# A change to a kernel

A Trainium2 kernel in raw Bass. Each change is traced through the code before it is run; then its result is given, and at the end why.

## The inputs

From the reference program:

~~~python
D_MODEL = 1024
BATCH = 1
SEQ = 512
DEPTH = 2
D_MIX = D_MODEL
HG_HEADS = 4
HG_DK = 128
HG_DV = 128
HG_W = HG_HEADS * HG_DV
HG_CHUNK = 64
NSA_HEADS = 8
NSA_KV_HEADS = 2
NSA_DH = 64
NSA_G = NSA_HEADS // NSA_KV_HEADS
NSA_W = NSA_HEADS * NSA_DH
KV_W = NSA_KV_HEADS * NSA_DH
CMP_BLOCK = 32
CMP_STRIDE = 16
CMP_HIDDEN = 128
SLC_BLOCK = 64
SLC_TOPK = 16
SLC_Q_BLOCK = 64
WINDOW = 512
Q_BLOCK = 128
FORCE_SCORE = 1e4
ROPE_THETA = 500000.0
ROPE_DIM = NSA_DH // 4
PLE_DIM = 256
RMS_EPS = 1e-6
IN_SPLITS = (HG_W,) * 5 + (NSA_W,) + (KV_W,) * 6 + (3 * NSA_HEADS, NSA_W)
IN_COLS = 5 * HG_W + NSA_W + 6 * KV_W + 3 * NSA_HEADS + NSA_W
N_MIXERS = 3
MEM_LEN = 256
DA_HEADS = 8
DA_HEAD_DIM = 64
DA_QBLOCK = 128
ROPE_THETA_2 = 10000.0
POOL_WINDOWS = (2, 4, 8, 16)
POOL_GROUPS = len(POOL_WINDOWS)
POOL_GROUP_DIM = D_MODEL // POOL_GROUPS
RET_HEADS = 4
RET_QK_DIM = D_MODEL // RET_HEADS
RET_V_DIM = 2 * RET_QK_DIM
RET_CHUNK = 128
XA_HEADS = 4
D_FF = 2816
LN_EPS = 1e-5
def setup_inputs(seed=0):
    out = dict(first_inputs(seed))
    for name, value in second_inputs(seed + 1).items():
        if name != "x":
            out[name + "_2"] = value
    return out
def setup_inputs(seed=0):
    import zlib
    import numpy as np
    out = dict(_drawn_inputs(seed))
    spreads = {}
    factors = {'norm_g': 2.875,
     'hgrn_onorm_g': 6.525,
     'nsa_qnorm_g': 8.0,
     'nsa_knorm_g': 8.0,
     'cmp_pe': 6.379,
     'ple_norm_g': 7.566,
     'da_lam_k_2': 2.735,
     'da_subln_g_2': 23.909,
     'pool_b_2': 4.067,
     'pool_scale_2': 25.389}
    for name, (base, spread) in spreads.items():
        noise = np.random.default_rng([zlib.crc32(name.encode()), seed]).standard_normal(out[name].shape)
        drawn = base * np.exp(spread * noise) if base else spread * noise
        out[name] = __import__('jax').numpy.asarray(drawn.astype(out[name].dtype))
    for name, factor in factors.items():
        out[name] = (out[name] * factor).astype(out[name].dtype)
    return out
~~~

## The kernel

This version passes the check below. Parts that the changes do not touch are left out, as marked.

~~~python
from contextlib import ExitStack
import numpy as np
import concourse.bass as bass
from concourse import mybir
P = 128
T = 512
TT = T // P
D = 1024
KC = D // P
DEPTH = 2
NF = 22
MEM = 256
MT = MEM // P
NH = 8
NC = 31
NPROJ = 28
# ... lines 17 to 23 left out
VG = 280
# ... lines 25 to 35 left out
NEG = -1e30
# ... lines 37 to 50 left out
CC, NCONST = columns([("mean", P), ("ident", P), ("block", P), ("e64", 32), ("e128", 32), ("rot", P)])
COUNTS = {
    "sumsq": dict(sq=KC, s2=KC - 2),
    "rms": dict(stat=1, act_stat=1, var=1, v=KC, xh=KC, xl=KC),
    "ln": dict(stat=2, act_stat=2, var=1, v=KC, xh=KC, xl=KC, hn=KC),
    "split": dict(xh=KC, xl=KC),
    "front": dict(slab=36, prod=36, took=2, ev_a=ACT_TOOK[-1], ev_v=DVE_TOOK[-1], kk=8, blocks=32, cmp_p=5, cmp_a=5,
                  cmp_v=3, lvl_k=4 * (LEVELS - 2), lvl_v=4 * LEVELS, lvl_p=4 * LEVELS, lbs=2, ax=12, hpv=4, ob=4,
                  gst=10, gsq=10, gvar=2, gact=2, grs=2, gbc=10, gused=10, rot=6, roped=6, xcos=6,
                  sil=1, ca_p=1, ca_v=2, ca_a=4, ca_t=1),
    "nsa": dict(qk=24, ex=64, mx=24, pn=24, tr=48, pt=48, pv=8, oe=4, yg=4, yh=4),
    "w_out": dict(slab=8, prod=4, took=4, r=KC // 2, sq=KC // 2, s2=KC - 2, s1=1, e2=1),
    "pg": dict(slab=8, prod=4, took=4, gates=1, r=KC, sq=KC, s2=KC - 2),
    "ffn_in": dict(slab=2 * NF, prod=NF, took=NF, hh=NF, hv=NF, hl=NF),
    "ffn_out": dict(slab=NF, prod=NF - TAIL + 4, took=4, r=KC // 2, sq=KC // 2, s2=KC - 2, s1=1, e2=1),
    "da_project": dict(slab=24, prod=16, took=2, rin=16, rcp=16, roped=16),
    "da_prep": dict(dp_v=3, dp_a=3, dp_p=1),
    "da": dict(qk=24, ex=64, mx=24, pn=32, tr=32, pt=32, pv=8, oe=8),
    "da_norm": dict(gst=8, gsq=8, gvar=1, gact=1, grs=1, gbc=8, gused=8),
    "xa_project": dict(slab=24, prod=16, took=10),
    "xa": dict(qk=16, ex=16, mx=16, pn=16, tr=16, pt=16, pv=4, oe=8),
    "xa_rest": dict(slab=8, prod=4, took=4),
    "pool": dict(slab=16, prod=12, took=6, pl=KC, plp=4, plz=KC, ple=KC, r=KC, sq=KC, s2=KC - 2),
    "split_memory": dict(msplit=2),
}
def plan():
# ... lines 77 to 91 left out
    now, stages = dict.fromkeys(sorted(keys), 0), []
    for kind, layer, which in order:
        add = dict(COUNTS[kind])
        if kind == "ln" and (layer, which) == (1, 3):
            add["xh"] = add["xl"] = add["hn"] = 0
        if kind == "ln" and (layer, which) == (1, 0):
# ... lines 98 to 100 left out
        if kind == "pg" and layer == 1:
            add["sq"] = add["s2"] = 0
        if kind == "w_out" and which == 0:
            add["s1"] = 0
        before = stages[-1]["kind"] if stages else None
        stages.append(dict(kind=kind, layer=layer, which=which, before=before, pooled=before == "pool",
# ... lines 107 to 125 left out
        self.n = start + per * trips
def flat(ap):
    return ap.rearrange("p o n -> p (o n)")
def program(nc, x_t, slabs, prm1, prm2, consts, rope, masks, cmp_tab, spread, causal, w1, pp_w, p_t,
            pool_w, mem_t, positions, out):
    f32, f32r, bf16, i32 = mybir.dt.float32, mybir.dt.float32r, mybir.dt.bfloat16, mybir.dt.int32
    A, F, AX = mybir.AluOpType, mybir.ActivationFunctionType, mybir.AxisListType.X
    stages, total = plan()
    n_slabs = total["slab"]
    assert n_slabs == slabs.shape[0] and n_slabs % 4 == 0, (n_slabs, slabs.shape)
    ctx = ExitStack()
    with ctx:
        def keep(name, shape, dt=f32):
# ... lines 139 to 144 stand in the diff
        wh = keep("wh", [P, RING, D], f32r)
        wl = keep("wl", [P, RING, D], f32r)
        cst = keep("cst", [P, NCONST])
        prm = keep("prm", [P, NPRM])
        ident_b = keep("ident_b", [P, P], bf16)
        causal_b = keep("causal_b", [P, P], bf16)
        sg = keep("sg", [P, 2, T])
        with nc.sbuf_tensor("w1v", [P, 16, P], f32) as w1v:
            pass
        with nc.sbuf_tensor("pa_even", [P, 2, 1280], f32) as pa_even:
# ... lines 155 to 160 stand in the diff
        small = keep("small", [P, 4, 2, 8])
# ... lines 162 to 173 stand in the diff
        (dpt,) = views([("dpt", [P, 2, TT, T], f32)])
        xh, xl = keep("xh", [P, KC, T], f32r), keep("xl", [P, KC, T], f32r)
# ... lines 176 to 182 stand in the diff
        (_, ax) = views([
            ("to_side", [P, NPROJ * T + TT * T + TT * VG + 2 * T + 8 * P + 2 * TT * 32 + 6 * P + 4 * T], f32),
# ... lines 185 to 191 stand in the diff
            ("xpa", [P, 2, TT, MEM], f32), ("xpt", [P, 2, MT, T], f32)])
        (_, _, pside, scaled_b) = views([("queries_room", [P, KC * T], f32), ("keys_values", [P, 2 * KC * MEM], f32),
                                              ("pside", [P, 16, P], f32), ("scaled_b", [P, KC], f32)])
        (padded,) = views([("padded", [P, 4, 16 + T], f32)])
        (_, xm, mh, ml) = views([("to_xm", [P, (2 * NF - 4) * T], f32), ("xm", [P, KC, MEM], f32),
                                 ("mh", [P, KC, MEM], f32r), ("ml", [P, KC, MEM], f32r)])
        hh, hl = keep("hh", [P, NF, T], f32r), keep("hl", [P, NF, T], f32r)
        pin = vt
        tot_a = proj[:, NZ:NZ + 2, :].rearrange("p a t -> p (a t)").rearrange("p (h t) -> p h t", h=4)
        tot_b = proj[:, NZ + 2, :].rearrange("p (h t) -> p h t", h=4)
        hidk = proj[:, NZ + 3, 0:64]
        hidv = proj[:, NZ + 3, 64:320].rearrange("p (g a c) -> p g a c", g=2, a=4)
        ad = proj[:, HZ:HZ + 4, :]
        kk_k, kk_v, ob, pct = sg, s12, hk, proj[:, NQ:NQ + 2, :]
        def keys(br, g):
            return proj[:, HF + 2 * br + g, :]
        def probs(u, head):
            if u % 2 == 0:
                return pa_even[:, head, :]
            return pa_odd[:] if head == 0 else flat(proj[:, KCM:KCM + 4, :])[:, 0:1280]
# ... lines 212 to 220 left out
        def da_cols(u, c, t):
            at = P * (t * (t + 1) // 2)
            return dpa[:, u % 2, c, at:at + (t + 1) * P]
        def turning(j, o):
            return (tb if j % 2 == 0 else sq)[:, o, :]
        bank = [ctx.enter_context(nc.psum_tensor(f"bank{i}", [P, T], f32)) for i in range(8)]
# ... lines 227 to 246 left out
        def cat(ap, n):
            return ap.rearrange("p (m o) -> p m o", o=1).broadcast_to([P, ap.shape[1], n])
        def level(lv, hd):
# ... lines 250 to 253 left out
            k = hk[:, hd, :].rearrange("p (b two m) -> p b two m", two=2, m=m)[:, :, 0, :]
# ... lines 255 to 263 left out
        loaded, params_in, side_in, block2_in, mem_in = (sem(n) for n in ("loaded", "params_in", "side_in",
# ... lines 265 to 268 left out
        S = {k: sem("s_" + k) for k in total if k not in ("slab", "prod", "took")}
        act_steps, dve_steps = sem("act_steps"), sem("dve_steps")
        blk = ctx.enter_context(nc.Block())
        @blk.sync
        def _(sp):
# ... lines 274 to 277 left out
            for ap, src in ((rop[:], rope), (msk[:], masks), (cmt[:], cmp_tab), (spr[:], spread[:, 0:6 * P]),
                            (side[:], w1[0, 0])):
                sp.dma_start(ap, src).then_inc(params_in, 16)
# ... lines 281 to 291 left out
        def _(pool):
            def low(n, i=None):
                pool.wait_ge(w_high, n + 1 if i is None else i * RING + (n + 1))
                nc.gpsimd.tensor_tensor(wl[:, n % RING, :], raw[:, n % RING, :], wh[:, n % RING, :], A.subtract
# ... lines 296 to 302 left out
            def norm(st):
                for c in range(KC):
# ... lines 305 to 307 left out
                    nc.gpsimd.tensor_tensor(xl[:, c, :], h[:, c, :] if st["kind"] == "ln" else tb[:, c % 2, :],
                                            xh[:, c, :], A.subtract).then_inc(S["xl"], 1)
            def centre_last(st):
                pool.wait_ge(mean_kept, 1)
                pool.wait_ge(S["stat"], st["stat"] + 2)
                for c in range(1, KC):
                    nc.gpsimd.tensor_tensor(h[:, c, :], h[:, c, :], s1, A.subtract).then_inc(centred, 1)
# ... lines 315 to 321 left out
            def front(st):
                chunk0 = st["slab"] + 8
                def decayed(lv, heads):
                    for hd in heads:
# ... lines 326 to 328 left out
                        nc.gpsimd.tensor_tensor(k, k, cat(odd, k.shape[2]), A.mult).then_inc(S["lvl_k"], 1)
# ... lines 330 to 369 left out
            for st, after in zip(stages, stages[1:] + [total]):
# ... lines 371 to 378 left out
                elif st["kind"] == "split_memory":
                    pool.wait_ge(S["msplit"], st["msplit"] + 1)
                    nc.gpsimd.tensor_tensor(ml[:], xm[:], mh[:], A.subtract).then_inc(S["msplit"], 1)
# ... lines 382 to 384 left out
        def _(pe):
            def passes(dst, high_l, low_l, high_r, low_r, first, last):
                w = dst.shape[1]
# ... lines 388 to 399 left out
            def part(dst, terms, first, last):
                w = dst.shape[1]
# ... lines 402 to 408 left out
            def pair(slab, kind, act_h, act_l, w, high_in=None, low_in=None):
                banks = [bank[2 * kind + o][:, 0:w] for o in range(2)]
                for k in range(KC if low_in is None else KC + 1):
# ... lines 412 to 423 left out
                    if k:
                        low_in(k - 1)
                        for o in range(2):
                            a, _ = tile_of(slab + o, k - 1)
# ... lines 428 to 469 left out
            def rms(st):
                if st["pooled"]:
                    return
                b_mean, b_sq, _ = stat_banks(st)
                if st["kind"] == "ln":
                    pe.wait_ge(S["s1"], st["s1"])
                    nc.tensor.matmul(b_mean, mean_m, s1, start=True, stop=False)
                pe.wait_ge(S["s2"], st["s2"])
                nc.tensor.matmul(b_sq, mean_m, s2, start=True, stop=False)
# ... lines 479 to 495 left out
            def front(st):
                token_major(st["slab"], st["took"], 4, xh, xl, TT, T, st["xl"] - KC)
                token_major(st["slab"] + 4, st["took"], 0, xh, xl, TT, VG, None)
# ... lines 499 to 514 left out
                def scan(lv, hd):
# ... lines 516 to 518 left out
                    q, k, b = proj[:, HQ + hd, :], hk[:, hd, :], bank[hd]
# ... lines 520 to 537 left out
                def hidden():
                    for b, (w, x, weights) in enumerate((
                            (side, blocks_k, (params_in, 80) if st["layer"] == 0 else (w1k_in, 16)),
                            (w1v, blocks_v, (side_in, 16 * (1 + 3 * st["layer"]))))):
# ... lines 542 to 547 left out
                def compressed():
                    pe.wait_ge(S["cmp_a"], st["cmp_a"] + 1)
                    for half in (0, 64):
                        last = nc.tensor.matmul(bank[7][half:half + 64, 0:2 * NC], par(COL1, "w2k", 64 * st["layer"], 64),
                                                hidk[:, 0:2 * NC], start=True, stop=True)
                    last.then_inc(S["cmp_p"], 1)
                    pe.wait_ge(S["cmp_a"], st["cmp_a"] + 3)
                    for g in range(2):
                        last = nc.tensor.matmul(bank[7][:, 128 + 64 * g:128 + 64 * g + 64],
                                                hidv[:, g, :, :].rearrange("p a c -> p (a c)"),
                                                par(COL1, "w2v", 64 * st["layer"], 64), start=True, stop=True)
                    last.then_inc(S["cmp_p"], 1)
                def square_sums(at, n, j, name):
                    pe.wait_ge(S["gsq"], st["gsq"] + at + j + 1)
                    nc.tensor.matmul(bank[6][0:16, :], group_m(name, j), sq[:, j % 2, :], start=(j == 0),
                                     stop=(j == n - 1)).then_inc(S["gst"], 1)
                def spread_rows(at, j, to):
                    if j == 0:
# ... lines 566 to 572 stand in the diff
                    if j >= 2:
                        pe.wait_ge(S["roped"], st["roped"] + j - 1)
                    nc.tensor.matmul(bank[j % 2][:], rot_m, proj[:, NORMED[j], :], start=True, stop=True
                                     ).then_inc(S["rot"], 1)
                for j in range(8):
                    chunk(j, range(KC))
                pe.wait_ge(took_a, st["took"] + 2)
                pe.wait_ge(took_v, st["took"] + 2)
                for lv in range(LEVELS):
                    for hd in range(4):
                        scan(lv, hd)
                        chunk(8 + lv, (2 * hd, 2 * hd + 1))
                        if (lv, hd) >= (8, 2):
# ... lines 586 to 620 left out
                for t in range(TT):
                    for hd in range(NH):
# ... lines 623 to 629 left out
                for j in range(4):
                    square_sums(6, 4, j, "e128")
# ... lines 632 to 636 left out
                pe.wait_ge(S["gused"], st["gused"] + 10)
                for g in range(2):
                    for t in range(TT):
                        last = nc.tensor.transpose(bank[6 + g][:, t * P:(t + 1) * P],
                                                   sg[:, t // 2, (t % 2) * 256 + g * P:(t % 2) * 256 + (g + 1) * P], ident)
                last.then_inc(S["ca_t"], 1)
                chunk(27, range(KC))
            def group_stats(st, n, name, spread_m):
                for j in range(n):
                    pe.wait_ge(S["gsq"], st["gsq"] + j + 1)
                    nc.tensor.matmul(bank[0][0:16, :], group_m(name, j), sq[:, j % 2, :], start=(j == 0),
                                     stop=(j == n - 1)).then_inc(S["gst"], 1)
                pe.wait_ge(S["grs"], st["grs"] + 1)
# ... lines 650 to 656 stand in the diff
                    g = 4 * unit + t
                    pe.wait_ge(S["pn"], st["pn"] + g + 1)
                    if g >= 2:
                        pe.wait_ge(S["pt"], st["pt"] + g - 1)
                    for k in range(dst_tiles(t)):
                        last = nc.tensor.transpose(bank[4 + t % 2][:, k * P:(k + 1) * P], src(t, k), ident)
                    last.then_inc(S["tr"], 1)
            def nsa(st):
                pe.wait_ge(S["roped"], st["roped"])
                def score_step(u, i):
                    n, (pair_, br) = 3 * u + i, (u // 2, u % 2)
                    if n >= 2:
                        pe.wait_ge(S["ex"], st["ex"] + 8 * ((n - 2) // 3) + (4, 6, 8)[(n - 2) % 3])
# ... lines 670 to 730 left out
            def pg(st):
                pe.wait_ge(took_a, st["took"])
                pe.wait_ge(took_v, st["took"])
                pe.wait_ge(side_in, 16 * (3 + 3 * st["layer"]))
                def embed(j, o):
                    for k in range(2):
                        last = nc.tensor.matmul(bank[4 + 2 * (j % 2) + o][:], side[:, 2 * (2 * j + o) + k, :],
# ... lines 738 to 799 left out
            def da(st):
# ... lines 801 to 830 left out
                for u in range(NH):
                    more = u + 1 < NH
# ... lines 833 to 844 left out
                values(NH - 1, st)
# ... lines 846 to 859 left out
            def xa(st):
                tiles_left = 0 if st["layer"] else 2
# ... lines 862 to 892 left out
            def pool_mix(st):
# ... lines 894 to 923 left out
                def statistics(c):
# ... lines 925 to 931 left out
                    elif c < KC - 2:
                        second.then_inc(S["s2"], 1)
                statistics(0)
                statistics(1)
                pe.wait_ge(S["r"], st["r"] + 4)
                token_major(st["slab"] + 8, st["took"] + 4, 4, mh, ml, MT, T, None)
                statistics(2)
                statistics(3)
                token_major(st["slab"] + 12, st["took"] + 5, 4, mh, ml, MT, T, None)
                for c in range(4, KC):
                    statistics(c)
            def xa_rest(st):
                products(st, st["slab"], st["took"], st["prod"], 4, st["xl"] - KC)
            pe.wait_ge(consts_made, 3)
            does = dict(rms=rms, ln=rms, front=front, nsa=nsa, w_out=w_out, pg=pg, ffn_in=ffn_in, ffn_out=ffn_out,
# ... lines 947 to 953 stand in the diff
        @blk.scalar
        def _(act):
            step = Steps(act, act_steps)
            table = nc.scalar.preload_act_table
            def high(n, slab=None):
                if isinstance(n, int):
                    if n >= n_slabs:
                        return
                    act.wait_ge(raw_in[n % RING], 16 * (n // RING + 1))
                    slot = n % RING
                else:
                    i, at = n
                    act.wait_ge(raw_in[at % RING], i * 16 + 16 * (at // RING + 1))
                    slot = at % RING
                nc.scalar.copy(wh[:, slot, :], raw[:, slot, :]).then_inc(w_high, 1)
            def squares(st, c):
                act.wait_ge(S["r"], st["r"] + c + 1)
                if c >= 2:
                    act.wait_ge(S["s2"], st["s2"] + c - 1)
                nc.scalar.activation(sq[:, c % 2, :], h[:, c, :], F.Square).then_inc(S["sq"], 1)
            def sumsq(st):
                for c in range(KC):
                    act.wait_ge(x_in[c], 16)
                    if c >= 2:
                        act.wait_ge(S["s2"], st["s2"] + c - 1)
                    nc.scalar.activation(sq[:, c % 2, :], h[:, c, :], F.Square).then_inc(S["sq"], 1)
            def pair_squares(st, j):
                for c in (2 * j, 2 * j + 1):
# ... lines 982 to 985 left out
                    if c >= 2:
                        act.wait_ge(S["s2"], st["s2"] + c - 1)
# ... lines 988 to 995 left out
            def norm(st):
                last_one = st["kind"] == "ln" and (st["layer"], st["which"]) == (1, 3)
                b_mean, b_var, b_y = stat_banks(st)
                act.wait_ge(S["stat"], st["stat"] + 1)
                if (st["kind"], st["layer"], st["which"]) == ("ln", 0, 0):
                    act.dma_start(dpos[:], positions.broadcast_to([P, T])).then_inc(block2_in, 16)
                    act.dma_start(dspr[:], spread).then_inc(block2_in, 16)
                if st["kind"] == "ln":
                    nc.scalar.activation(sg[:, 0, :], b_mean, F.Square).then_inc(S["act_stat"], 1)
# ... lines 1005 to 1008 left out
                for c in range(KC):
                    if (st["kind"], st["layer"], st["which"]) == ("ln", 1, 0) and c in (2, 6):
# ... lines 1011 to 1015 left out
                    else:
                        b = par(COL2, "ln_b", (st["layer"] * 4 + st["which"]) * KC + c)
                        if last_one:
                            nc.scalar.activation(h[:, c, :], v, F.Identity, bias=b).then_inc(final, 1)
                        elif (st["layer"], st["which"]) == (1, 0):
# ... lines 1021 to 1062 left out
            def front(st):
                act.wait_ge(S["xl"], st["xl"])
                act.wait_ge(S["v"], st["v"])
                act.dma_start(w1v[:], w1[st["layer"], 1]).then_inc(side_in, 16)
                copy_tiles(st["slab"], st["prod"], 4, TT, vt[:], T)
                copy_tiles(st["slab"] + 4, st["prod"] + 4, 0, TT, vgt[:], VG)
# ... lines 1069 to 1072 left out
                def chunk(j):
# ... lines 1074 to 1076 left out
                    if j < 4:
                        nc.scalar.activation(hk[:, j, :], b, F.Sigmoid, scale=-1.0).then_inc(S["ev_a"], 1)
# ... lines 1079 to 1088 left out
                def placed(b, kk, x):
                    act.wait_ge(S["kk"], st["kk"] + 4 * b + 4)
                    tok = kk.rearrange("p g (c i r) -> p i g c r", i=8, r=2)[:, :, :, :, 0]
                    for i in range(16):
                        nc.scalar.activation(x[:, i, :].rearrange("p (g c) -> p g c", g=2),
                                             tok[:, i % 8, :, i // 8:i // 8 + NC], F.Identity,
                                             bias=par(COL1, "pe", (st["layer"] * 2 + b) * 16 + i)).then_inc(S["blocks"], 1)
# ... lines 1096 to 1158 left out
                nc.scalar.activation(sg[0:16, 0, :], s2[0:16, :], F.Abs_reciprocal_sqrt).then_inc(S["gact"], 1)
# ... lines 1160 to 1165 left out
                act.dma_start(side[:], pp_w[st["layer"]]).then_inc(side_in, 16)
                act.dma_start(pin[:, 0:2, :], p_t[st["layer"]]).then_inc(side_in, 16)
# ... lines 1168 to 1178 left out
                nc.scalar.activation(sg[:], sg[:], F.Exp, scale=0.125).then_inc(S["ca_a"], 1)
# ... lines 1180 to 1189 left out
                nc.scalar.activation(tb[0:16, 0, :], s2[0:16, :], F.Abs_reciprocal_sqrt).then_inc(S["gact"], 1)
# ... lines 1191 to 1197 left out
            def group_rstd(st):
                table(F.Abs_reciprocal_sqrt)
                act.wait_ge(S["gvar"], st["gvar"] + 1)
                nc.scalar.activation(sg[0:16, 0, :], s2[0:16, :], F.Abs_reciprocal_sqrt).then_inc(S["gact"], 1)
# ... lines 1202 to 1262 left out
            def pg(st):
                table(F.Sigmoid)
                for j in range(4):
# ... lines 1266 to 1273 left out
                    step(nc.scalar.activation(sg[:, 0, :], bank[2 * (j % 2)][:], F.Sigmoid))
                    nc.scalar.activation(sg[:, 1, :], bank[2 * (j % 2) + 1][:], F.Sigmoid).then_inc(took_a, 1)
                    if st["layer"] == 0:
# ... lines 1277 to 1281 left out
                if st["layer"] == 0:
                    high(st["slab"] + 7 + RING)
                    act.dma_start(side[:], w1[1, 0]).then_inc(w1k_in, 16)
                else:
                    act.dma_start(prm[:, 0:NPRM2], prm2).then_inc(side_in, 16)
            def ffn_in(st):
                table(F.Silu)
                def two(i):
                    for j in range(2):
                        act.wait_ge(prod, i * 2 + (st["prod"] + j + 1))
                        nc.scalar.activation(sg[:, j, :], bank[2 * j][:], F.Silu).then_inc(took_a, 1)
# ... lines 1293 to 1313 left out
            def da_prep(st):
                table(F.Sin)
                act.wait_ge(S["dp_v"], st["dp_v"] + 2)
                nc.scalar.activation(drop[:, 1, :], tb[:, 0, :], F.Sin).then_inc(S["dp_a"], 1)
                act.wait_ge(S["dp_v"], st["dp_v"] + 3)
                nc.scalar.activation(drop[:, 0, :], tb[:, 1, :], F.Sin).then_inc(S["dp_a"], 1)
# ... lines 1320 to 1339 left out
            def da(st):
                table(F.Exp)
                act.wait_ge(S["dp_p"], st["dp_p"])
                nc.scalar.activation(lam[:, 0:2], bank[6][:, 0:2], F.Exp, scale=float(D)).then_inc(S["dp_a"], 1)
                def exps(u, i):
                    if u >= NH:
# ... lines 1346 to 1368 left out
                for u in range(NH):
# ... lines 1370 to 1378 left out
                out_head(NH - 1)
            def da_norm(st):
                act.wait_ge(S["oe"], st["oe"])
                group_squares(st, [dq[:, j, :] for j in range(NH)])
# ... lines 1383 to 1461 left out
            for ap, src in ((cst[:], consts), (tb[:, 0, 0:P], causal), (prm[:, 0:NPRM1], prm1)):
# ... lines 1463 to 1468 left out
            does = dict(rms=norm, ln=norm, split=split, front=front, nsa=nsa, w_out=w_out, pg=pg, ffn_in=ffn_in,
                        ffn_out=ffn_out, da_prep=da_prep, da_project=da_project, da=da, da_norm=da_norm,
                        xa_project=xa_project, xa=xa, pool=pool_mix, xa_rest=xa_rest, split_memory=split_memory)
            for st in stages[1:]:
                if st["kind"] in does:
                    if st["kind"] == "ln" and (st["layer"], st["which"]) == (1, 0):
# ... lines 1475 to 1477 left out
        def _(dve):
            step = Steps(dve, dve_steps)
            V = nc.vector
            def newton(y, var, tmp, dst):
                step(V.scalar_tensor_tensor(out=tmp, in0=y, scalar=-0.5, in1=y, op0=A.mult, op1=A.mult))
                step(V.tensor_tensor(tmp, tmp, var, A.mult))
                return V.scalar_tensor_tensor(out=dst, in0=tmp, scalar=1.5, in1=y, op0=A.add, op1=A.mult)
            def clear_sums(ln):
                step(V.memset(s2, 0.0))
                if ln:
                    step(V.memset(s1, 0.0))
            def add_squares(st, c, sem_, value):
                dve.wait_ge(sem_, value)
                if c < KC - 2:
                    V.tensor_tensor(s2, s2, sq[:, c % 2, :], A.add).then_inc(S["s2"], 1)
                    dve.wait_ge(S["s2"], st["s2"] + c + 1)
# ... lines 1494 to 1497 left out
            def lower(st, c, src):
                dve.wait_ge(S["xh"], st["xh"] + c + 1)
                V.tensor_tensor(xl[:, c, :], src, xh[:, c, :], A.subtract).then_inc(S["xl"], 1)
                dve.wait_ge(S["xl"], st["xl"] + c + 1)
            def norm(st):
                ln = st["kind"] == "ln"
                last_one = ln and (st["layer"], st["which"]) == (1, 3)
                unsplit = ln and (st["layer"], st["which"]) == (1, 0)
                var, (b_mean, b_var, b_y) = sq[:, 0, :], stat_banks(st)
                if ln:
                    if (st["layer"], st["which"]) == (0, 0):
# ... lines 1509 to 1511 left out
                    if last_one:
                        V.tensor_copy(s1, b_mean).then_inc(mean_kept, 1)
                    dve.wait_ge(S["stat"], st["stat"] + 2)
                    step(V.tensor_tensor(b_var, b_var, sg[:, 0, :], A.subtract))
                    V.tensor_scalar(var, b_var, 0.0, eps, A.max, A.add).then_inc(S["var"], 1)
                    step(V.tensor_tensor(sg[:, 0, :], h[:, 0, :], b_mean, A.subtract))
# ... lines 1518 to 1523 left out
                step(V.scalar_tensor_tensor(out=sg[:, 1, :], in0=b_y, scalar=-0.5, in1=var, op0=A.mult, op1=A.mult))
                step(V.tensor_tensor(sg[:, 1, :], sg[:, 1, :], b_y, A.mult))
                step(V.scalar_tensor_tensor(out=b_var, in0=sg[:, 1, :], scalar=1.5, in1=b_y, op0=A.add, op1=A.mult))
                for c in range(KC):
                    if ln:
                        g = par(COL2, "ln_g", (st["layer"] * 4 + st["which"]) * KC + c)
                        if c and last_one:
                            dve.wait_ge(centred, c)
                        elif c:
                            step(V.tensor_tensor(sg[:, c % 2, :], h[:, c, :], b_mean, A.subtract))
                        if c >= 2:
                            dve.wait_ge(*((final, c - 1) if last_one else (S["hn"], st["hn"] + c - 1)))
                        src = h[:, c, :] if last_one and c else sg[:, c % 2, :]
                    else:
                        g = par(COL1, "norm_g" if st["which"] == 0 else "ple_g", st["layer"] * KC + c)
# ... lines 1539 to 1544 left out
                if unsplit or (ln and (st["layer"], st["which"]) == (0, 0)):
# ... lines 1546 to 1548 left out
            def split(st):
                for c in range(KC - 2 if st["which"] == 1 else 0, KC):
                    lower(st, c, (proj[:, (HGO if c < 4 else NZ - 4) + c, :], h[:, c, :], xq[:, c, :])[st["which"]])
            def copy_pairs(step0, pairs, dst, w=T):
                with dve.Fori(0, pairs // 2) as i:
                    for j in range(2):
                        dve.wait_ge(prod, i * 2 + (step0 + j + 1))
                        V.tensor_copy(flat(dst[:, bass.ds(i * 4 + 2 * j + 1, 1), :]), bank[2 * j + 1][:, 0:w]
                                      ).then_inc(took_v, 1)
            def copy_tiles(step0, banks, tiles, dst, w):
                dve.wait_ge(prod, step0 + 4)
                for t in range(1, tiles, 2):
                    last = V.tensor_copy(dst[:, t, 0:w], bank[banks + t][:, 0:w])
# ... lines 1562 to 1573 stand in the diff
                def chunk(j):
# ... lines 1575 to 1586 stand in the diff
                    k, f = hk[:, hd, :], proj[:, HF + hd, :]
                    dve.wait_ge(S["ev_a"], st["ev_a"] + 2 * hd + 2)
                    dve.wait_ge(S["lbs"], st["lbs"] + 2)
                    if st["layer"]:
                        step(V.tensor_scalar(f, f, lbt[:, 1, hd:hd + 1], lbt[:, 0, hd:hd + 1], A.mult, A.add))
                        step(V.tensor_scalar(k, k, lbt[:, 1, hd:hd + 1], None, A.mult))
                    dve.wait_ge(S["ev_v"], st["ev_v"] + hd + 1)
                    V.memset(ad[:, hd, :], 0.0).then_inc(S["lvl_v"], 1)
                step(V.memset(hidv, 0.0))
                V.memset(kc[:], 0.0).then_inc(S["cmp_v"], 1)
                for lv in range(1, LEVELS):
                    for hd in range(4):
                        q, f = proj[:, HQ + hd, :], proj[:, HF + hd, :]
# ... lines 1600 to 1616 left out
                        last = V.tensor_tensor(qv, qv, cat(even, qv.shape[2]), A.mult)
                        if lv < LEVELS - 1:
                            if lv > 2:
                                dve.wait_ge(S["lvl_k"], st["lvl_k"] + 4 * (lv - 3) + hd + 1)
                            new = (tot_b if lv % 2 else tot_a)[:, hd, 0:even.shape[1]]
# ... lines 1622 to 1637 left out
                step(newton(ksm[:, 2, 0:n], ksm[:, 1, 0:n], ksm[:, 0, 0:n], ksm[:, 0, 0:n]))
                V.scalar_tensor_tensor(out=kc[:, :, 0:NC], in0=bank[7][:, 0:n].rearrange("p (g c) -> p g c", g=2),
                                       scalar=par(COL1, "kn", st["layer"] * 3),
                                       in1=ksm[:, 0, 0:n].rearrange("p (g c) -> p g c", g=2), op0=A.mult,
                                       op1=A.mult).then_inc(S["cmp_v"], 1)
                rows_rstd(0, sg)
                chunk(19)
                def normed(j):
                    dve.wait_ge(S["gbc"], st["gbc"] + j + 1)
                    g = par(COL1, "qn", st["layer"]) if j < 4 else par(COL1, "kn", st["layer"] * 3 + j - 3)
# ... lines 1648 to 1671 left out
                s = sg[:].rearrange("p a (t h c) -> p (a t) h c", t=2, h=NH)
                flat_s = sg[:].rearrange("p a (t c) -> p (a t) c", c=32)
                mx, den = ksm[:, 0, 0:TT * NH], ksm[:, 1, 0:TT * NH]
                def seen(i, n=NH):
                    return cmt[:, i, :, :].rearrange("p t (o c) -> p t o c", o=1).broadcast_to([P, TT, n, 32])
                dve.wait_ge(S["ca_p"], st["ca_p"] + 1)
                for o in range(2):
                    step(V.tensor_tensor(s[:, :, o:NH:2, :], bank[2 + o][:].rearrange("p (t h c) -> p t h c", t=TT, h=4),
                                         seen(1, 4), A.add))
                step(V.tensor_reduce(mx, flat_s, AX, A.max))
                V.tensor_tensor(flat_s, flat_s, cat(mx, 32), A.subtract).then_inc(S["ca_v"], 1)
# ... lines 1683 to 1692 left out
                for hd in range(4):
                    dve.wait_ge(S["gbc"], st["gbc"] + 6 + hd + 1)
                    V.scalar_tensor_tensor(out=ob[:, hd, :], in0=ob[:, hd, :], scalar=par(COL1, "onorm", st["layer"]),
# ... lines 1696 to 1753 left out
            def residual(st, j, a, banks, ln):
# ... lines 1755 to 1769 left out
                if ln:
                    for o in range(2):
                        ins = V.tensor_tensor(s1, s1, h[:, 2 * j + o, :], A.add)
                        if j == 2 and o:
                            ins.then_inc(S["s1"], 1)
                            dve.wait_ge(S["s1"], st["s1"] + 1)
# ... lines 1776 to 1790 left out
            def pg(st):
                if st["layer"] == 0:
                    clear_sums(False)
                for j in range(4):
                    dve.wait_ge(took_a, st["took"] + j + 1)
                    if j == 3:
                        if st["layer"]:
# ... lines 1798 to 1800 left out
                    step(V.tensor_tensor(tb[:, 0, :], sg[:, 0, :], bank[4 + 2 * (j % 2)][:], A.mult))
                    V.tensor_tensor(tb[:, 1, :], sg[:, 1, :], bank[5 + 2 * (j % 2)][:], A.mult).then_inc(took_v, 1)
# ... lines 1803 to 1806 left out
                    if st["layer"]:
                        dve.wait_ge(S["r"], st["r"] + 2 * j + 2)
                        continue
                    for o in range(2):
                        add_squares(st, 2 * j + o, S["sq"], st["sq"] + 2 * j + o + 1)
            def ffn_in(st):
                with dve.Fori(0, NF // 2) as i:
                    for j in range(2):
                        dve.wait_ge(took_a, i * 2 + (st["took"] + j + 1))
                        V.tensor_tensor(tb[:, j, :], sg[:, j, :], bank[2 * j + 1][:], A.mult).then_inc(took_v, 1)
                        dve.wait_ge(S["hh"], i * 2 + (st["hh"] + j + 1))
                        V.tensor_tensor(flat(hl[:, bass.ds(i * 2 + j, 1), :]), tb[:, j, :],
                                        flat(hh[:, bass.ds(i * 2 + j, 1), :]), A.subtract).then_inc(S["hl"], 1)
            def da_prep(st):
                V.tensor_tensor(lam[:, 0:2], par(COL2, "lam_q", 0, 2), par(COL2, "lam_k", 0, 2), A.mult
# ... lines 1822 to 1827 stand in the diff
                step(V.tensor_scalar(k, ang, float(1 / (2 * np.pi)), None, A.mult))
                step(V.tensor_scalar(k, k, ROUND, None, A.add))
                step(V.tensor_scalar(k, k, ROUND, None, A.subtract))
                parts = (6.28125, 0.0019340515136718750, 2 * np.pi - 6.28125 - 0.0019340515136718750)
                src = ang
                for p in parts:
                    step(V.scalar_tensor_tensor(out=r, in0=k, scalar=-float(p), in1=src, op0=A.mult, op1=A.add))
                    src = r
                r2 = tb[:, 1, :]
                step(V.tensor_scalar(r2, r, float(np.pi / 2), None, A.add))
                V.tensor_scalar(r, r, PI, -PI, A.min, A.max).then_inc(S["dp_v"], 1)
                step(V.tensor_scalar(k, r2, float(np.pi), None, A.is_gt))
                step(V.scalar_tensor_tensor(out=r2, in0=k, scalar=-float(2 * np.pi), in1=r2, op0=A.mult, op1=A.add))
                V.tensor_scalar(r2, r2, PI, -PI, A.min, A.max).then_inc(S["dp_v"], 1)
                dve.wait_ge(S["dp_a"], st["dp_a"] + 2)
            def da_project(st):
                def home(c):
                    return (dq if c < KC else dk)[:, c % KC, :]
                def cosine(j, o):
                    c = 2 * j + o
                    V.scalar_tensor_tensor(out=home(c), in0=bank[2 * (j % 2) + o][:], scalar=0.125 if c < KC else 1.0,
                                           in1=drop[:, 0, :], op0=A.mult, op1=A.mult).then_inc(S["rin"], 1)
                def roped(j, o):
                    c = 2 * j + o
                    step(V.tensor_tensor(turning(j, o), turning(j, o), drop[:, 1, :], A.mult))
# ... lines 1853 to 1864 left out
            def da(st):
                def peaks(u, i):
                    if u >= NH:
# ... lines 1868 to 1875 left out
                def mix(u, i):
                    if u >= NH:
# ... lines 1878 to 1894 left out
                step(V.tensor_tensor(lam[:, 2:3], lam[:, 1:2], lam[:, 0:1], A.subtract))
                step(V.tensor_scalar(lam[:, 2:3], lam[:, 2:3], LAM_INIT, None, A.subtract))
# ... lines 1897 to 1899 left out
                for u in range(NH):
# ... lines 1901 to 1906 left out
            def da_norm(st):
                dve.wait_ge(S["oe"], st["oe"])
                group_rstd(st, NH, LN_EPS)
                for j in range(NH):
# ... lines 1911 to 1915 left out
                lower(st, NH - 1, dq[:, NH - 1, :])
# ... lines 1917 to 1940 left out
            def pool_mix(st):
                step(V.memset(padded[:, :, 0:16], 0.0))
                step(V.tensor_tensor(scaled_b[:], par(COL2, "pool_b", 0, KC), par(COL2, "pool_s", 0, KC), A.mult))
                def average(g):
                    for o in range(2):
# ... lines 1946 to 1953 left out
                        step(V.tensor_tensor(sg[:, 0, 0:16], src[:, 16:32], par(COL2, "cnt", 16 * g, 16), A.mult))
                        step(V.tensor_tensor(z[:, 0:16], sg[:, 0, 0:16], z[:, 0:16], A.subtract))
                        V.scalar_tensor_tensor(out=z[:, 16:T], in0=src[:, 32:16 + T], scalar=1.0 / 2 ** (g + 1),
                                               in1=z[:, 16:T], op0=A.mult, op1=A.subtract).then_inc(S["pl"], 1)
# ... lines 1958 to 1976 left out
            V.tensor_tensor(lbt[:, 2, :], par(COL1, "lb", 4, 4), par(COL1, "lb", 0, 4), A.subtract
                            ).then_inc(consts_made, 1)
            does = dict(sumsq=sumsq, rms=norm, ln=norm, split=split, front=front, nsa=nsa, w_out=w_out, pg=pg, ffn_in=ffn_in,
# ... lines 1980 to 1984 left out
def shape_constants():
    eye = np.eye(P, dtype=np.float32)
    group = np.arange(P) // 64
    e64, e128 = np.zeros((P, 32), np.float32), np.zeros((P, 32), np.float32)
    e64[:, 14], e64[:, 15] = (group == 0) / 64, (group == 1) / 64
    e128[:, 14:16] = 1 / 128
    block = (group[:, None] == group[None, :]).astype(np.float32) / 64
    def rotation(half, width):
        r = np.zeros((P, P), np.float32)
# ... lines 1994 to 2000 left out
    consts = np.concatenate([np.full((P, P), 1 / D, np.float32), eye, block, e64, e128, rotation(8, 16)], 1)
    inv = np.float32(500000.0) ** (-np.arange(0, 16, 2, dtype=np.float32) / np.float32(16))
    ang = np.arange(T, dtype=np.float32)[None, :] * inv[:, None].astype(np.float32)
    rope = np.zeros((P, 2, T), np.float32)
    rope[:, 0] = 1
    for m in range(P):
        if m % 64 < 16:
            rope[m, 0], rope[m, 1] = np.cos(ang[m % 8]), np.sin(ang[m % 8])
    s, t = np.arange(P)[:, None], np.arange(P)[None, :]
    masks = [s == t] + [(s // (2 * m) == t // (2 * m)) & (s % (2 * m) < m) & (t % (2 * m) >= m)
                        for m in (1, 2, 4, 8, 16, 32, 64)]
    masks = np.stack(masks, 1).astype(np.int32)
    tok = np.arange(TT)[None, :, None] * P + np.arange(P)[:, None, None]
    seen = (np.arange(32)[None, None, :] * 16 + 31 <= tok)
    cmp_tab = np.stack([seen.astype(np.float32), np.where(seen, 0, NEG).astype(np.float32)], 1)
    spread = np.zeros((16, 8, P), np.float32)
    for j in range(8):
        spread[2 * j, j, 0:64] = 1
        spread[2 * j + 1, j, 64:P] = 1
# ... lines 2020 to 2026 stand in the diff
    slabs = []
    def chunk(w, c0):
        slabs.append(w[:, c0:c0 + P].reshape(KC, P, P).transpose(1, 0, 2).reshape(P, D))
    def tokens(w):
        for q in range(4):
            slabs.append(w[256 * q:256 * q + 256].reshape(2, P, 512).transpose(1, 0, 2).reshape(P, D))
    def ffn(l, i):
        for f in range(NF):
            chunk(ffn_w_in[l, i], f * P)
            chunk(ffn_w_in[l, i], NF * P + f * P)
        for f in range(NF):
            slabs.append(ffn_w_out[l, i, f * P:(f + 1) * P])
    for l in range(DEPTH):
        w = w_in[l]
        tokens(w[:, 1024:1536])
        tokens(np.concatenate([w[:, 3456:3584], w[:, 3712:3840], w[:, 3840:3864],
                               np.zeros((D, 512 - VG), w.dtype)], 1))
# ... lines 2044 to 2050 left out
    for l in range(DEPTH):
        ffn(l, 0)
        if l == 0:
            for c in range(2 * KC):
                chunk(da_w_qkv[0], c * P)
            for half in range(2):
                tokens(da_w_qkv[0][:, 2 * D + 512 * half:2 * D + 512 * half + 512])
# ... lines 2058 to 2062 left out
        def memory(half=None):
# ... lines 2064 to 2066 left out
            else:
                tokens(xa_wkv[l][:, D + 512 * half:D + 512 * half + 512])
# ... lines 2069 to 2081 left out
    return np.ascontiguousarray(np.stack(slabs))
def by_chunk(v):
    return np.ascontiguousarray(v.reshape(-1, P).T)
def kernel(x, p, norm_g, w_in, hgrn_lb, hgrn_onorm_g, nsa_qnorm_g, nsa_knorm_g, cmp_pe, cmp_w1, cmp_w2,
# ... lines 2086 to 2090 left out
    (x, p, norm_g, w_in, hgrn_lb, hgrn_onorm_g, nsa_qnorm_g, nsa_knorm_g, cmp_pe, cmp_w1, cmp_w2, w_out, ple_norm_g,
     w_pg, w_pp, mem_2, positions_2, ffn_w_in_2, ffn_w_out_2, ln_g_2, ln_b_2, da_w_qkv_2, da_w_o_2, da_lam_q_2,
     da_lam_k_2, da_subln_g_2, pool_w_2, pool_b_2, pool_scale_2, xa_wq_2, xa_wkv_2, xa_wo_2) = (
        np.asarray(a) for a in (
# ... lines 2095 to 2098 left out
    def twice(v):
        return np.concatenate([v.T, v.T], 0)
    def padded(v):
        return np.concatenate([v.T, np.zeros((64, v.shape[0]), v.dtype)], 0)
    prm1 = np.concatenate([
        by_chunk(norm_g), by_chunk(ple_norm_g), by_chunk(hgrn_onorm_g), twice(nsa_qnorm_g),
        twice(nsa_knorm_g.reshape(-1, 64)), by_chunk(hgrn_lb), by_chunk(cmp_pe),
        cmp_w2[:, 0].transpose(1, 0, 2).reshape(P, -1), cmp_w2[:, 1].transpose(1, 0, 2).reshape(P, -1)], 1)
    prm2 = np.concatenate([
        by_chunk(ln_g_2), by_chunk(ln_b_2), by_chunk(da_subln_g_2), by_chunk(pool_b_2), by_chunk(pool_scale_2),
        padded(da_lam_q_2[0]), padded(da_lam_k_2[0]), const["inv"], const["cnt"]], 1)
    arrays = dict(
# ... lines 2111 to 2113 left out
        prm1=prm1, prm2=prm2, consts=const["consts"], rope=const["rope"],
        masks=const["masks"], cmp_tab=const["cmp_tab"], spread=const["spread"], causal=const["causal"],
        w1=cmp_w1.reshape(DEPTH, 2, 16, P, P).transpose(0, 1, 3, 2, 4),
        pp_w=w_pp.reshape(DEPTH, 2, P, KC, P).transpose(0, 2, 3, 1, 4).reshape(DEPTH, P, 16, P),
        p_t=p[:, 0].reshape(DEPTH, T, 2, P).transpose(0, 3, 2, 1),
        pool_w=pool_w_2[0].reshape(4, 2, P, 2, P).transpose(2, 0, 3, 1, 4).reshape(P, 16, P),
        mem_t=mem_2[0].reshape(MEM, KC, P).transpose(2, 1, 0),
        positions=positions_2)
    arrays = {"in_" + k: np.ascontiguousarray(v) for k, v in arrays.items()}
    nc = bacc.Bacc("TRN2", target_bir_lowering=False, num_devices=1, dynamic_dma_scratch_size=1024)
    args = {k[3:]: nc.dram_tensor(k, a.shape, mybir.dt.from_np(a.dtype), kind="ExternalInput").ap()
            for k, a in arrays.items()}
    out = nc.dram_tensor("out", (D, T), mybir.dt.float32, kind="ExternalOutput").ap()
    program(nc, out=out, **args)
    r = run_bass_kernel_spmd(nc, [arrays], core_ids=[0])
    return np.ascontiguousarray(r.results[0]["out"].T)[None]
~~~

## The check

Each version is built for the chip and then run in the instruction-level simulator with its race detector on. The run must end, and the outputs must be finite and agree with the reference within bounds. A version can fail by a data race, a semaphore race, a deadlock, NaN or inf, wrong values, a read of memory that it has not written, or a refusal by the build. The simulator fills memory that was never written with NaN and refuses most reads of bytes that still belong to an earlier tile.

## Change 1, to the kernel above

~~~diff
--- before.py
+++ after.py
@@ -139,6 +139,12 @@
             return ctx.enter_context(nc.sbuf_tensor(name, shape, dt))
         def sem(name):
             return ctx.enter_context(nc.semaphore(name))
+        def views(specs):
+            made = []
+            with ExitStack() as scope:
+                for name, shape, dt in specs:
+                    made.append(scope.enter_context(nc.sbuf_tensor(name, shape, dt)))
+            return made
         kc = keep("kc", [P, 2, 32])
         h = keep("h", [P, KC, T])
         raw = keep("raw", [P, RING, D])
@@ -155,6 +161,7 @@
             pass
         tb = keep("tb", [P, 2, T])
         sq = keep("sq", [P, 2, T])
+        (rstd_r,) = views([("rstd_r", [64, T], f32r)])
         s12 = keep("s12", [P, 2, T])
         s1, s2 = s12[:, 0, :], s12[:, 1, :]
         vc = keep("vc", [P, 2, P])
@@ -162,12 +169,6 @@
         ksm = keep("ksm", [P, 3, 64])
         lbt = keep("lbt", [P, 4, 4])
         lam = keep("lam", [P, 36])
-        def views(specs):
-            made = []
-            with ExitStack() as scope:
-                for name, shape, dt in specs:
-                    made.append(scope.enter_context(nc.sbuf_tensor(name, shape, dt)))
-            return made
         with nc.sbuf_tensor("x_room", [P, 2 * KC * T], f32):
             pass
         (ptt,) = views([("ptt", [P, 2, 2, TT, T], f32)])
@@ -176,7 +177,7 @@
         (proj, vt, vgt, rop, msk, cmt, spr, hk, side, pa_odd) = views([
             ("proj", [P, NPROJ, T], f32), ("vt", [P, TT, T], f32), ("vgt", [P, TT, VG], f32),
             ("rop", [P, 2, T], f32), ("msk", [P, 7 + 1, P], i32), ("cmt", [P, 2, TT, 32], f32),
-            ("spr", [16, 6 * P], f32), ("hk", [P, 4, T], f32), ("side", [P, 16, P], f32), ("pa_odd", [P, 1280], f32)])
+            ("spr", [64, 6 * P], f32), ("hk", [P, 4, T], f32), ("side", [P, 16, P], f32), ("pa_odd", [P, 1280], f32)])
         (_, blocks_k, blocks_v) = views([
             ("to_kw", [P, NPROJ * T + TT * T + TT * VG + 2 * T + 8 * P + 2 * TT * 32 + 6 * P + 4 * T + 16 * P], f32),
             ("blocks_k", [P, 16, 2 * NC], f32), ("blocks_v", [P, 16, 2 * NC], f32)])
@@ -185,7 +186,10 @@
             ("ax", [P, 4, 768], f32)])
         (dq, dk, dv, drop, dspr, dpa) = views([
             ("dq", [P, KC, T], f32), ("dk", [P, KC, T], f32), ("dv", [P, TT, D], f32),
-            ("drop", [P, 2, T], f32), ("dspr", [16, 8 * P], f32), ("dpa", [P, 2, 2, 1280], f32)])
+            ("drop", [P, 2, T], f32), ("dspr", [64, 8 * P], f32), ("dpa", [P, 2, 2, 1280], f32)])
+        (_, spread_r) = views([("to_spr", [P, NPROJ * T + TT * T + TT * VG + 2 * T + 8 * P + 2 * TT * 32], f32),
+                               ("spread_r", [64, 6 * P], f32r)])
+        (_, dspread_r) = views([("to_dspr", [P, 2 * KC * T + TT * D + 2 * T], f32), ("dspread_r", [64, 8 * P], f32r)])
         (dpos,) = views([("dpos", [P, T], i32)])
         (xq, xk, xv, xpa, xpt) = views([
             ("xq", [P, KC, T], f32), ("xk", [P, KC, MEM], f32), ("xv", [P, MT, D], f32),
@@ -566,7 +570,7 @@
                         pe.wait_ge(S["grs"], st["grs"] + (1 if at == 0 else 2))
                     if j >= 2:
                         pe.wait_ge(S["gused"], st["gused"] + at + j - 1)
-                    nc.tensor.matmul(bank[to][:], spr[:, j * P:(j + 1) * P], s1[0:16, :],
+                    nc.tensor.matmul(bank[to][:], spread_r[:, j * P:(j + 1) * P], rstd_r[:],
                                      start=True, stop=True).then_inc(S["gbc"], 1)
                 def turn(j):
                     pe.wait_ge(S["gused"], st["gused"] + j + 1)
@@ -650,7 +654,7 @@
                 for j in range(n):
                     if j >= 2:
                         pe.wait_ge(S["gused"], st["gused"] + j - 1)
-                    nc.tensor.matmul(bank[2 + j % 2][:], spread_m[:, j * P:(j + 1) * P], s1[0:16, :],
+                    nc.tensor.matmul(bank[2 + j % 2][:], spread_m[:, j * P:(j + 1) * P], rstd_r[:],
                                      start=True, stop=True).then_inc(S["gbc"], 1)
             def transposes(st, unit, src, dst_tiles, tiles):
                 for t in tiles:
@@ -947,7 +951,7 @@
                         da_project=da_project, da=da, xa_project=xa_project,
                         xa=xa, pool=pool_mix, xa_rest=xa_rest,
                         da_norm=lambda st: (pe.wait_ge(S["oe"], st["oe"]), pe.wait_ge(block2_in, 16 * 2),
-                                            group_stats(st, NH, "e128", dspr)))
+                                            group_stats(st, NH, "e128", dspread_r)))
             for st in stages:
                 if st["kind"] in does:
                     does[st["kind"]](st)
@@ -1562,12 +1566,17 @@
                     if t + 2 < tiles:
                         step(last)
                 last.then_inc(took_v, 1)
+            def rows_split(rows):
+                step(V.tensor_copy(rstd_r[0:16, :], rows))
+                V.tensor_tensor(rstd_r[32:48, :], rows, rstd_r[0:16, :], A.subtract).then_inc(S["grs"], 1)
             def group_rstd(st, n, eps):
+                step(V.memset(s1[0:64, :], 0.0))
                 dve.wait_ge(S["gst"], st["gst"] + n)
                 V.tensor_scalar(s2[0:16, :], bank[0][0:16, :], eps, None, A.add).then_inc(S["gvar"], 1)
                 dve.wait_ge(S["gvar"], st["gvar"] + 1)
                 dve.wait_ge(S["gact"], st["gact"] + 1)
-                newton(sg[0:16, 0, :], s2[0:16, :], sg[0:16, 1, :], s1[0:16, :]).then_inc(S["grs"], 1)
+                step(newton(sg[0:16, 0, :], s2[0:16, :], sg[0:16, 1, :], sg[0:16, 1, :]))
+                rows_split(sg[0:16, 1, :])
             def front(st):
                 copy_tiles(st["prod"], 4, TT, vt[:], T)
                 copy_tiles(st["prod"] + 4, 0, TT, vgt[:], VG)
@@ -1575,12 +1584,18 @@
                     dve.wait_ge(prod, st["prod"] + 8 + j + 1)
                     V.tensor_copy(proj[:, CHUNKS[j], :], bank[4 + j % 2][:]).then_inc(S["ev_v"], 1)
                 def rows_var(nth, n):
+                    if nth == 0:
+                        step(V.memset(s1[0:64, :], 0.0))
+                        if st["layer"] == 0:
+                            dve.wait_ge(params_in, 80)
+                            step(V.tensor_copy(spread_r[:], spr[:]))
                     dve.wait_ge(S["gst"], st["gst"] + n)
                     V.tensor_scalar(s2[0:16, :], bank[6][0:16, :], RMS_EPS, None, A.add).then_inc(S["gvar"], 1)
                 def rows_rstd(nth, w):
                     dve.wait_ge(S["gvar"], st["gvar"] + nth + 1)
                     dve.wait_ge(S["gact"], st["gact"] + nth + 1)
-                    newton(w[0:16, 0, :], s2[0:16, :], w[0:16, 1, :], s1[0:16, :]).then_inc(S["grs"], 1)
+                    step(newton(w[0:16, 0, :], s2[0:16, :], w[0:16, 1, :], w[0:16, 1, :]))
+                    rows_split(w[0:16, 1, :])
                 for j in range(4, 8):
                     chunk(j)
                 for hd in range(4):
@@ -1822,6 +1837,7 @@
                                 ).then_inc(S["dp_v"], 1)
                 step(V.tensor_scalar(par(COL2, "subln"), par(COL2, "subln"), 1.0 - LAM_INIT, None, A.mult))
                 dve.wait_ge(block2_in, 16 * 2)
+                step(V.tensor_copy(dspread_r[:], dspr[:]))
                 ang, k, r = sg[:, 0, :], sg[:, 1, :], tb[:, 0, :]
                 step(V.tensor_copy(ang, dpos[:]))
                 step(V.tensor_scalar(ang, ang, par(COL2, "inv"), None, A.mult))
@@ -2020,7 +2036,9 @@
     causal = np.where(t <= s, 0, NEG).astype(np.float32)
     inv2 = (1.0 / (np.float32(10000.0) ** (np.arange(0, 64, 2, dtype=np.float32) / np.float32(64)))).astype(np.float32)
     cnt = np.stack([1.0 / np.minimum(np.arange(16) + 1, 2 ** (g + 1)) for g in range(4)]).astype(np.float32)
-    return dict(consts=consts, rope=rope, masks=masks, cmp_tab=cmp_tab, spread=spread.reshape(16, 8 * P),
+    rows = np.zeros((64, 8 * P), np.float32)
+    rows[0:16] = rows[32:48] = spread.reshape(16, 8 * P)
+    return dict(consts=consts, rope=rope, masks=masks, cmp_tab=cmp_tab, spread=rows,
                 causal=causal, inv=inv2[np.arange(P) % 32][:, None],
                 cnt=np.tile(cnt.reshape(1, 64), (P, 1)))
 def weight_slabs(w_in, w_out, w_pg, ffn_w_in, ffn_w_out, da_w_qkv, da_w_o, xa_wq, xa_wkv, xa_wo):
~~~

### Trace

1. The hunks in order.
- `views` moves up; no allocation changes.
- New view `rstd_r` [64, T] f32r, freed at once, placed just before `s12`.
- The old definition of `views` is removed.
- `spr` grows from 16 to 64 partitions.
- `dspr` grows to 64 partitions; new f32r views `spread_r` [64, 768] and `dspread_r` [64, 1024].
- `spread_rows` (PE): operands become `spread_r`, `rstd_r`; semaphores `grs`, `gused`, `gbc` as before.
- `group_stats` (PE): the moving operand becomes `rstd_r`; banks 2 and 3.
- `da_norm` passes `dspread_r`.
- New `rows_split` (DVE) carries the `grs` increment; `group_rstd` gains a memset of `s1[0:64]`, and `newton` ends in `sg[0:16, 1, :]`.
- `rows_var(0)` gains the same memset and, at layer 0, a copy `spr` to `spread_r`; `rows_rstd` calls `rows_split`.
- `da_prep` gains a copy `dspr` to `dspread_r`.
- Host `spread` becomes [64, 1024], rows 0:16 and 32:48 filled.

2. Aliasing. `rstd_r` takes 512 × 4 = 2048 bytes per partition and is freed; `s12` is allocated next at the same address, so `rstd_r` lies on `s12[:, 0, :]`, which is `s1`. The padding of `to_spr` is NPROJ·T + TT·T + TT·VG + 2T + 8P + 2·TT·32, matching `proj`, `vt`, `vgt`, `rop`, `msk` (8 × 128), `cmt` (2 × 4 × 32); so `spread_r` lies on `spr`. `to_dspr` is 2·KC·T + TT·D + 2T, matching `dq`, `dk`, `dv`, `drop`; so `dspread_r` lies on `dspr`. Bytes per partition do not change, so there is no growth in space.

3. Values. With K = 64, the output is spread[0:16]ᵀ·high + spread[32:48]ᵀ·low plus rows 16:32 and 48:64 times zero. High plus low is the old `s1[0:16]` value. The in-place `newton` writes `dst` = `tmp` with `in0=tmp`, the same elements in the same order, after two `step` waits. The sum is the old result provided rows 16:32 and 48:64 are finite.

4. Are rows 16:32 and 48:64 of `rstd_r` written before the PE reads them? Under the name `rstd_r` only rows 0:16 and 32:48 are written. The others are written as `s1[0:64, :]` by the memset, the same bytes by step 2. They are views of raw Bass tensors, and the passing code writes bytes under one name and reads under another, but for f32r operands its printed writers (`wh`, `wl`, `xl`, `ml`, `hl`) all write under the f32r name. Here the matmul consumes 32 partitions whose last writer is an f32 memset on `s1`. The Trainium skill does not say whether the build demands an f32r producer for these bytes or whether the simulator tracks ownership across such views. The bytes hold zeros, which need no rounding. This remains an open risk, not shown by a printed line.

5. Operand legality in `rows_split`. The subtract has inputs `rows` and `rstd_r[0:16, :]`, both starting at partition 0, so the two-quadrant rule on inputs is met; the output starts at partition 32, a quadrant start, with 16 partitions. The Trainium skill's page "VectorE: DVE Perf Modes" restricts the start of inputs and treats a different output quadrant only as a held instruction. The copy is followed by `step`, which closes the same-engine read. The matmul operands both start at partition 0 with K = 64, M = 128, N = 512, one bank.

6. The in-place copies. `spread_r` over `spr` is an exact overlap, element for element. The wait `params_in, 80` counts five DMAs × 16 (`rop`, `msk`, `cmt`, `spr`, `side`), the same constant the PE uses in `hidden`. The PE reads `spread_r` after `grs` ≥ base + 1, raised by `rows_split`, which follows the stepped copy. At layer 1 the bytes must survive; the old code also read `spr` there with no printed reload. For `dspr`: `block2_in, 32` covers `dpos` and `dspr`, and the copy is stepped. The PE reads it in `group_stats` after `grs`, raised later on DVE. The view `dpos` starts at `dq`'s address, not `dspr`'s.

7. Does the memset in `rows_var(0)` destroy live data in `s12`? `kk_v = s12`, read by ACT in `placed(1, ...)` with `blocks` increments. The old code wrote `s2[0:16]` in `rows_var(0)` after only `dve.wait_ge(S["gst"], st["gst"] + n)`, and `s2` is half of `kk_v`, so by that point the reads of `kk_v` were ordered. The new memset stands before that wait, so it relies on earlier DVE waits. The call of `rows_var(0, …)` lies in lines 1622 to 1637, which are left out. The printed lines after them use `bank[7]` from `compressed`, which follows `hidden` and so all `blocks` reads; whether such a wait precedes `rows_var(0)` is not printed. If the call precedes those waits, the memset races with `placed`; this is possible, not shown.

8. Second round in `front`. `rows_rstd(1, tb)` rewrites `rstd_r` rows 0:16 and 32:48. The PE's six earlier spread matmuls must be done: DVE's `normed(j)` waits `gbc` up to base + 6, and PE issues `square_sums(6, …)` later on its queue, with matmuls completing in program order; `gst` + 10 gates `rows_var(1)`. Rows 16:32 and 48:64 of `s1` must stay zero between rounds; no printed `front` line writes `s1` after the memset, and finite values there meet zero weights in any case.

9. The memset in `group_rstd`. It follows `dve.wait_ge(S["oe"], st["oe"])`. The last other reader of `s1` is the PE's `matmul(b_mean, mean_m, s1, …)` of the preceding `ln`, covered by DVE's `S["stat"] + 2` wait in `norm`. Pool's `centre_last` reads `s1` only in the last stage. A later `clear_sums(ln)` zeroes `s1` as it did when `newton` left values there; the PE's reads now span 64 partitions, but they are the same instructions behind the same `gbc` waits.

10. Counts. `grs` is still raised once per call: 2 in `front`, 1 in `da_norm`. `newton`'s last instruction now carries the `step` increment only. `sg[0:16, 1, :]` and `tb[0:16, 1, :]` were already `tmp`; they are now read until `grs`, on DVE itself, and other engines' later writes follow `grs` through `gbc`.

11. Weighing. No printed line gives a fault certain on every schedule. The riskiest new access is the memset of `s1[0:64]` in `rows_var(0)`, ahead of the `gst` wait, against ACT's reads of `kk_v`; its closing wait is among the omitted lines, most plausibly the compression waits next to it. Second comes the f32r read of rows written only under `s1`, closed for values by the stepped memset and the `grs` wait. The forecast is a pass, with moderate confidence.

Verdict before the run: it passes the check (chance of passing: 57 in 100).

### Result

The version read memory that it had not written, or went out of bounds.

~~~text
RuntimeError: Attempt to read data for sbuf tensor rstd_r (id: 20) accessed memory that's potentially conflicting with
  - s12 (line 139, 
~~~

## Trying a fix

Step 4 left this as an open risk. `rstd_r` (id 20) conflicts with `s12` because the memset writes its zero rows as `s1`; the message is cut after "line 139". Both memsets need those bytes rewritten as `rstd_r`. A copy mirrors the one into `spread_r`.

~~~diff
--- before.py
+++ after.py
@@ -1572,4 +1572,5 @@
             def group_rstd(st, n, eps):
                 step(V.memset(s1[0:64, :], 0.0))
+                step(V.tensor_copy(rstd_r[:], s1[0:64, :]))
                 dve.wait_ge(S["gst"], st["gst"] + n)
                 V.tensor_scalar(s2[0:16, :], bank[0][0:16, :], eps, None, A.add).then_inc(S["gvar"], 1)
@@ -1587,4 +1588,5 @@
                     if nth == 0:
                         step(V.memset(s1[0:64, :], 0.0))
+                        step(V.tensor_copy(rstd_r[:], s1[0:64, :]))
                         if st["layer"] == 0:
                             dve.wait_ge(params_in, 80)
~~~

After the copy all 64 rows of `rstd_r` have a writer of that name, and `rows_split` replaces only rows 0:16 and 32:48 under the same name. Both copies are stepped, no counted semaphore changes and no space is added. The remaining risks are a left-out access of `s1` between the two rounds in `front`, and the early memset of step 7. The run reached a read of `rstd_r`, so a pass is likely. Chance of passing: 82 in 100.

The patched version passed the check.

The run confirms that the refusal goes once all 64 rows are written as `rstd_r`; it does not test either hunk alone, and the patched version was not run on a chip. By the code the same zeros stay in the same bytes, so the patch only quiets the check, at the price of one more stepped DVE copy per memset. The forecast's "no counted semaphore changes" holds for the semaphores of `COUNTS`; each added `step` also raises `dve_steps`, whose count `Steps` keeps itself.

## Why change 1 failed

The rule comes from the check's description and the message: most reads are refused where the bytes still belong to another tensor, and this one was. The passing kernel read `s1[0:16, :]` in these matmuls, which `newton` had written under the same name. By the printed code, the 32 partitions held zeros before the read, ordered by `step` and `grs`; on this point only the checker objects. The calls of `rows_var` stand in left-out lines, so for `front` this assumes that no left-out line writes those rows of `s1` between the memset and the read. A chip run: not run.

The trace in hindsight. Step 4 found the place: "Under the name `rstd_r` only rows 0:16 and 32:48 are written. The others are written as `s1[0:64, :]`". It then called this "an open risk, not shown by a printed line". That was false: the memset, `rows_split` and the matmul are all printed, and the check's description states the refusal. The remark that the passing code "writes bytes under one name and reads under another" was assumed; step 4 quoted no such pair. The diff itself hinted at the rule, since `spread_r` and `dspread_r` are each fully written under their own names before use.

Step 11 closed the read "for values", which does not answer ownership, and ranked it below the memset race of step 7. The patched version keeps the memset ahead of the `gst` wait, and no race was reported. Step 11's "No printed line gives a fault certain on every schedule" is also false: the ownership of the 32 partitions does not depend on the schedule, and the lines that decide it are printed.

To carry over. When a change adds a view over another tensor's bytes, list every partition and column that each read through the view takes and check that each was last written under the view's own name; a zero fill through the other name leaves those bytes owned by the other tensor, and the simulator refuses most such reads.
